# A change to a kernel

A Trainium2 kernel in raw Bass for eight cores. Each change is traced through the code before it is run; then its result is given, and at the end why.

## The inputs

From the reference program:

~~~python
D_MODEL = 1024
BATCH = 8
SEQ = 2048
DEPTH = 1
DEC_BATCH = 128
DEC_SEQ = 8
PAST_LEN = 16384
PAGE_SIZE = 128
MIX_WIDTH = D_MODEL
CONV_DIM = MIX_WIDTH // 2
CONV_GROUPS = 8
CONV_K = 3
HEADS_B = 8
HEAD_DIM_B = (MIX_WIDTH - CONV_DIM) // HEADS_B
CHUNK_DIM = HEADS_B * HEAD_DIM_B
CHUNK = 128
D_FF = ((8 * D_MODEL // 3 + 127) // 128) * 128
PLE_DIM = 256
IN_COLS = 3 * CONV_DIM + 2 * CHUNK_DIM
EPS = 1e-6
kernel_name = "hymba_conv_gmlp_macaron_step"
def setup_inputs(seed: int = 0) -> dict:
    key = jax.random.key(seed)
    ks = iter(jax.random.split(key, 40))
    f32 = jnp.float32
    def nrm(shape, scale):
        return jax.random.normal(next(ks), shape, f32) * scale
    def gain(shape):
        return 1.0 + 0.05 * jax.random.normal(next(ks), shape, f32)
    d = {}
    d["x_prompt"] = nrm((BATCH, SEQ, D_MODEL), 1.0)
    d["x_sample"] = nrm((DEC_BATCH, DEC_SEQ, D_MODEL), 1.0)
    d["p_prompt"] = nrm((DEPTH, BATCH, SEQ, PLE_DIM), 1.0)
    d["p_sample"] = nrm((DEPTH, DEC_BATCH, DEC_SEQ, PLE_DIM), 1.0)
    d["state_conv"] = nrm((DEPTH, DEC_BATCH, CONV_K - 1, CONV_DIM), 1.0)
    d["ffn1_pre_g"] = gain((DEPTH, D_MODEL))
    d["ffn1_post_g"] = gain((DEPTH, D_MODEL))
    d["ffn1_w_gate"] = nrm((DEPTH, D_MODEL, D_FF), D_MODEL ** -0.5)
    d["ffn1_w_up"] = nrm((DEPTH, D_MODEL, D_FF), D_MODEL ** -0.5)
    d["ffn1_w_down"] = nrm((DEPTH, D_FF, D_MODEL), D_FF ** -0.5)
    d["mix_pre_g"] = gain((DEPTH, D_MODEL))
    d["mix_post_g"] = gain((DEPTH, D_MODEL))
    d["w_in"] = nrm((DEPTH, D_MODEL, IN_COLS), D_MODEL ** -0.5)
    d["conv_w"] = nrm((DEPTH, CONV_K, CONV_DIM), CONV_K ** -0.5)
    d["v_norm_g"] = gain((DEPTH, HEADS_B, HEAD_DIM_B))
    d["w_s"] = nrm((DEPTH, HEADS_B, CHUNK, CHUNK), CHUNK ** -0.5)
    d["b_s"] = 1.0 + nrm((DEPTH, HEADS_B, CHUNK), 0.1)
    d["out_g_a"] = gain((DEPTH, CONV_DIM))
    d["out_g_b"] = gain((DEPTH, CHUNK_DIM))
    d["w_out"] = nrm((DEPTH, MIX_WIDTH, D_MODEL), MIX_WIDTH ** -0.5)
    d["ffn2_pre_g"] = gain((DEPTH, D_MODEL))
    d["ffn2_post_g"] = gain((DEPTH, D_MODEL))
    d["ffn2_w_gate"] = nrm((DEPTH, D_MODEL, D_FF), D_MODEL ** -0.5)
    d["ffn2_w_up"] = nrm((DEPTH, D_MODEL, D_FF), D_MODEL ** -0.5)
    d["ffn2_w_down"] = nrm((DEPTH, D_FF, D_MODEL), D_FF ** -0.5)
    d["ple_w_gate"] = nrm((DEPTH, D_MODEL, D_MODEL), D_MODEL ** -0.5)
    d["ple_w_proj"] = nrm((DEPTH, PLE_DIM, D_MODEL), PLE_DIM ** -0.5)
    d["ple_post_g"] = gain((DEPTH, D_MODEL))
    return d
~~~

## The kernel

This version passes the check below. Parts that the changes do not touch are left out, as marked.

~~~python
import numpy as np
import concourse.bass as bass
import concourse.mybir as mybir
from concourse.bass_utils import run_bass_kernel_spmd
F32 = mybir.dt.float32
BF16 = mybir.dt.bfloat16
AF = mybir.ActivationFunctionType
ALU = mybir.AluOpType
AX = mybir.AxisListType
NCORES = 8
D = 1024
FF = 2816
NFF = 22
SEQ = 2048
NSAMP = 128
NTOK = SEQ + NSAMP
WMAX = 1152
PLE = 256
EPS = 1e-6
NSLOT = 8
SLOT_EL = 4096
NFILL = 44
BIGF = 13824
G1POST, GMPRE, GMPOST, G2PRE, G2POST, GPLE = range(6)
NGAIN = 6
CW, CGV, CGA, CGB, CG1 = 0, 12, 16, 20, 24
NGC = 32
_COLLECT = None
_USED = None
class Ev:
    __slots__ = ("sem", "val", "key", "idx")
    def __init__(self, sem, val, key, idx=None):
        self.sem, self.val, self.key, self.idx = sem, val, key, idx
def _flat(evs, out):
    for e in evs:
        if e is None:
            continue
        if isinstance(e, (list, tuple)):
            _flat(e, out)
        else:
            out.append(e)
    return out
class Eng:
    def __init__(self, nc, e, name):
        self.e, self.name = e, name
        self.sem = nc.alloc_semaphore("sem_" + name)
        self.n = 0
        self.idx = 0
        self.seen = {}
    def wait(self, *evs):
        best = {}
        for ev in _flat(evs, []):
            if ev.key not in best or best[ev.key].val < ev.val:
                best[ev.key] = ev
        for ev in best.values():
            if self.seen.get(ev.key, 0) >= ev.val:
                continue
            self.e.wait_ge(ev.sem, ev.val)
            self.seen[ev.key] = ev.val
            if _COLLECT is not None and ev.idx is not None:
                _COLLECT.add((ev.key, ev.idx))
    def mark(self, ins):
        self.idx += 1
        if _USED is not None and (self.name, self.idx) not in _USED:
            return Ev(self.sem, self.n, self.name, self.idx)
        self.n += 1
        ins.then_inc(self.sem, 1)
        return Ev(self.sem, self.n, self.name, self.idx)
class DmaSem:
    def __init__(self, nc, name):
        self.sem = nc.alloc_semaphore(name)
        self.name = name
        self.n = 0
    def add(self, ins):
        self.n += 16
        ins.then_inc(self.sem, 16)
        return Ev(self.sem, self.n, self.name)
class Bank:
    def __init__(self, ap):
        self.t = ap
        self.free = []
class Pass:
    def __init__(self, idx, rows, tiles, sample):
        self.idx, self.rows, self.tiles, self.sample = idx, rows, tiles, sample
        self.nb = len(rows)
    def tile_of(self, b):
        return [ti for ti in range(len(self.tiles)) if b in self.blocks(ti)][0]
    def blocks(self, ti):
        c0, w = self.tiles[ti]
        return list(range(c0 // 128, (c0 + w) // 128))
PASSES = [
# ... lines 92 to 94 left out
def build_program():
    nc = bass.Bass("TRN2", target_bir_lowering=False)
    def din(name, shape):
        return nc.dram_tensor(name, list(shape), F32, kind="ExternalInput").ap()
    def dout(name, shape):
        return nc.dram_tensor(name, list(shape), F32, kind="ExternalOutput").ap()
    x_d = din("x", [NTOK, D])
    xT_d = din("xT", [128, 8 * NTOK])
# ... lines 103 to 111 left out
    y_d = dout("y", [NTOK, D])
# ... lines 113 to 116 left out
    SP = Eng(nc, nc.sync, "sp")
    PE = Eng(nc, nc.tensor, "pe")
    ACT = Eng(nc, nc.scalar, "act")
    DVE = Eng(nc, nc.vector, "dve")
    POOL = Eng(nc, nc.gpsimd, "pool")
    h_t = nc.alloc_sbuf_tensor("h", [128, 9, D], F32)
    nT_t = nc.alloc_sbuf_tensor("nT", [128, 8, WMAX], BF16)
    big_t = nc.alloc_sbuf_tensor("big", [128, 2 * BIGF], BF16)
    ring_t = nc.alloc_sbuf_tensor("ring", [128, NSLOT, SLOT_EL], BF16)
    gain_t = nc.alloc_sbuf_tensor("gains", [128, 3, D], F32)
    zsc_t = nc.alloc_sbuf_tensor("zsc", [128, 2, D], F32)
    sg_t = nc.alloc_sbuf_tensor("sg", [128, 2, 512], F32)
    nbr_t = nc.alloc_sbuf_tensor("nbr", [128, 2, 8, 128], BF16)
    ones_t = nc.alloc_sbuf_tensor("ones", [128, 128], BF16)
    wmT_t = nc.alloc_sbuf_tensor("wmT", [128, 8, 128], BF16)
    wmTs_t = nc.alloc_sbuf_tensor("wmTs", [128, 8, 128], BF16)
    bbc_t = nc.alloc_sbuf_tensor("bbc", [128, 4, 128], F32)
    gc_t = nc.alloc_sbuf_tensor("gc", [128, NGC], F32)
    st_t = nc.alloc_sbuf_tensor("st", [128, 16, 4], F32)
    sv_t = nc.alloc_sbuf_tensor("sv", [128, 4, 3, 8], F32)
    carry_t = nc.alloc_sbuf_tensor("carry", [128, 4, 2], F32)
    sct_t = nc.alloc_sbuf_tensor("sct", [128, 4, 32], F32)
    ncv_t = sct_t
    bigf = big_t[:].bitcast(F32)
    hmid = big_t[:, 0:NFF * WMAX].rearrange("p (j s) -> p j s", j=NFF)
    ZR, YAB, MIXO = 0, 4608, 9216
    pT_v = bigf[:, 12672:12672 + 1152].bitcast(BF16).rearrange("p (k s) -> p k s", k=2)
    def nb(b, j0):
        return hmid[:, j0:j0 + 8, b * 128:(b + 1) * 128]
    def gb(b):
        i = b % 6
        return zsc_t[:, i - 4, :] if i >= 4 else bigf[:, 1024 * i:1024 * (i + 1)]
    ps = [nc.alloc_psum_tensor("ps%d" % i, [128, 1024], F32) for i in range(4)]
    banks = [Bank(ps[i // 2][:, 512 * (i % 2):512 * (i % 2) + 512]) for i in range(8)]
    rot = {"n": 0}
    def take(b):
        assert b.free is not None
        PE.wait(b.free)
        b.free = None
        return b
    def get_bank():
        i = rot["n"] % 8
        rot["n"] += 1
        return take(banks[i])
    def get_pair():
        i = (rot["n"] + 1) // 2 % 4
        rot["n"] = 2 * i + 2
        return ps[i], take(banks[2 * i]), take(banks[2 * i + 1])
    def mm_group(out_ap, pairs, wait=None, kwait=None):
        PE.wait(wait)
        n = len(pairs)
        ins = None
        for i, (l, r) in enumerate(pairs):
            if kwait is not None:
                PE.wait(kwait[i])
            ins = nc.tensor.matmul(out_ap, l, r, start=(i == 0), stop=(i == n - 1))
        return PE.mark(ins)
    def act(wait, **kw):
        ACT.wait(wait)
        return ACT.mark(nc.scalar.activation(**kw))
    def stt(wait, out, in0, scalar, in1, op0=ALU.mult, op1=ALU.mult):
        DVE.wait(wait)
        return DVE.mark(nc.vector.scalar_tensor_tensor(out=out, in0=in0, scalar=scalar, in1=in1, op0=op0, op1=op1))
    def tt(wait, out, in0, in1, op):
        DVE.wait(wait)
        return DVE.mark(nc.vector.tensor_tensor(out=out, in0=in0, in1=in1, op=op))
    def copy_v(wait, out, in_):
        DVE.wait(wait)
        return DVE.mark(nc.vector.tensor_copy(out, in_))
    slot_sem = [[DmaSem(nc, "slot%d_%d" % (i, hf)) for hf in range(2)] for i in range(NSLOT)]
    slot_rel = [None] * NSLOT
    fill_ev = {}
    wr = {"issued": 0, "used": 0, "limit": 2 * NFILL, "owed": 0}
    MAXFLY = 3
    FULL, HALF = SLOT_EL, SLOT_EL // 2
    FILL_W = [FULL] * 16 + [HALF] + [FULL] * 5 + [FULL] * 2 + [FULL] * 16 + [HALF] + [FULL] * 2 + [HALF]
    assert len(FILL_W) == NFILL
    def issue_next():
        f = wr["issued"]
        if f >= 2 * NFILL:
            return
        if f >= wr["limit"]:
            wr["owed"] += 1
            return
        s = f % NSLOT
        POOL.wait(slot_rel[s], fill_ev.get(f - MAXFLY))
        ev = []
        for o in range(0, FILL_W[f % NFILL], HALF):
            ev.append(slot_sem[s][o // HALF].add(
                nc.gpsimd.dma_start(out=ring_t[:, s, o:o + HALF], in_=w_d[f % NFILL, :, o:o + HALF])))
        fill_ev[f] = ev
        wr["issued"] += 1
    def hold_fills(n=0):
        wr["limit"] = wr["issued"] + n
    def pay_owed(wait, limit=2 * NFILL):
        POOL.wait(wait)
        wr["limit"] = limit
        n, wr["owed"] = wr["owed"], 0
        for _ in range(n):
            issue_next()
    def release(f, ev):
        slot_rel[f % NSLOT] = ev
        issue_next()
    def next_fill():
        f = wr["used"]
        wr["used"] += 1
        return f, fill_ev[f]
    def slot(f, kw, n):
        return ring_t[:, f % NSLOT, 0:kw * n].rearrange("p (k n) -> p k n", k=kw)
    gain_sem = [DmaSem(nc, "gain%d" % i) for i in range(3)]
    gain_ev = {}
    def gain_load(i, wait=None):
        if i >= 2 * NGAIN:
            return
        SP.wait(wait)
        gain_ev[i] = gain_sem[i % 3].add(nc.sync.dma_start(
            out=gain_t[:, i % 3, :], in_=gain_d[i % NGAIN:i % NGAIN + 1, :].broadcast_to([128, D])))
    def gain(i):
        return gain_t[:, i % 3, :]
    st_n = {"i": 0}
    def rstd_of(src, junk, wait, n, c=1.0):
        e = st_n["i"] % 16
        st_n["i"] += 1
        s = st_t[:, e, :]
        e1 = act(wait, out=junk, in_=src, func=AF.Square, accum_out=s[:, 0:1])
        e2 = act([e1], out=s[:, 1:2], in_=s[:, 0:1], func=AF.Ln, bias=c * EPS, scale=c / n)
        e3 = act([e2], out=s[:, 2:3], in_=s[:, 1:2], func=AF.Exp, scale=-0.5)
        return s[:, 2:3], e3
    nT_ev = {}
    t_sem = [DmaSem(nc, "t%d" % i) for i in range(2)]
    t_ev = [None, None]
    t_n = {"i": 0}
    def turn_buffer():
        i = t_n["i"] % 2
        return nbr_t[:, i, :, :], t_ev[i]
    def turn(b, src, wait):
        i = t_n["i"] % 2
        t_n["i"] += 1
        SP.wait(wait, t_ev[1 - i])
        nT_ev[b] = t_ev[i] = t_sem[i].add(
            nc.sync.dma_start(out=nT_t[:, :, b * 128:(b + 1) * 128], in_=src, transpose=True))
    h_ev = {}
    def pre(b, gi, dst, junk_wait=None):
        r, e3 = rstd_of(h_t[:, b, :], dst, [h_ev[b], junk_wait], D)
        e = stt([e3, gain_ev[gi]], dst, h_t[:, b, :].rearrange("p (k s) -> p k s", k=8), r,
                gain(gi).rearrange("p (k s) -> p k s", k=8))
        return e
    pc = {"ev": None}
    def pchain(ins):
        pc["ev"] = POOL.mark(ins)
        POOL.wait(pc["ev"])
        return pc["ev"]
    CB = 10368
    wst_v = bigf[:, CB:CB + 1024].rearrange("p (h s) -> p h s", h=8)
    wss_v = bigf[:, CB + 1024:CB + 1088].rearrange("p (h s) -> p h s", h=8)
    mask_v = bigf[:, CB + 1088:CB + 1216]
    mbd_v = bigf[:, CB + 1216:CB + 1344]
    h_sem = [DmaSem(nc, "h%d" % b) for b in range(9)]
    xt_sem = [DmaSem(nc, "xt%d" % i) for i in range(3)]
    hflat = h_t[:].rearrange("p b d -> p (b d)")
    XT = {(0, ti): hflat[:, 8 * c0:8 * (c0 + w)] for ti, (c0, w) in enumerate(PASSES[0].tiles)}
    XT[1, 0] = bigf[:, 8192:12288]
    XT[1, 1] = bigf[:, 4096:8192]
    xt_ev = {}
    def xt_load(P, ti, wait=None):
        c0, w = P.tiles[ti]
        SP.wait(wait)
        o = 8 * (c0 if P.idx == 0 else WMAX + c0)
        xt_ev[P.idx, ti] = xt_sem[ti].add(nc.sync.dma_start(out=XT[P.idx, ti], in_=xT_d[:, o:o + 8 * w]))
    def x_load(P, b, wait=None):
        SP.wait(wait)
        h_ev[b] = h_sem[b].add(nc.sync.dma_start(out=h_t[:, b, :], in_=x_d[P.rows[b]:P.rows[b] + 128, :]))
    c_sem = DmaSem(nc, "consts")
    gc_sem = DmaSem(nc, "gcol")
    xt_load(PASSES[0], 0)
    ev_gc = gc_sem.add(nc.sync.dma_start(out=gc_t[:], in_=gcol_d))
    xt_load(PASSES[0], 1)
    ev_ones = pchain(nc.gpsimd.memset(ones_t[:], 1.0 / 512.0))
    pchain(nc.gpsimd.memset(mask_v, 1.0))
    pchain(nc.gpsimd.affine_select(out=mask_v, in_=mask_v, compare_op=ALU.is_ge, fill=0.0, base=0,
                                   pattern=[[1, 128]], channel_multiplier=-1))
    mbd3 = mbd_v.rearrange("p (q s) -> p q s", q=16)
    pchain(nc.gpsimd.memset(mbd_v, 1.0))
    pchain(nc.gpsimd.affine_select(out=mbd3, in_=mbd3, compare_op=ALU.is_ge, fill=0.0, base=0,
                                   pattern=[[-8, 16], [0, 8]], channel_multiplier=1))
    pchain(nc.gpsimd.affine_select(out=mbd3, in_=mbd3, compare_op=ALU.is_ge, fill=0.0, base=7,
                                   pattern=[[8, 16], [0, 8]], channel_multiplier=-1))
    pchain(nc.gpsimd.affine_select(out=mbd_v, in_=mbd_v, compare_op=ALU.is_ge, fill=0.0, base=0,
                                   pattern=[[1, 128]], channel_multiplier=-1))
    for _ in range(2):
        issue_next()
    ev_pc = pchain(nc.gpsimd.memset(carry_t[:], 0.0))
    xt_load(PASSES[0], 2, [ev_pc])
    while wr["issued"] < NSLOT:
        issue_next()
    act([ev_ones], out=st_t[:, 0, 0:1], in_=ones_t[:, 0:1], func=AF.Ln)
    def warm_up(n):
        PE.wait(ev_ones, banks[7].free)
        for _ in range(n):
            ins = nc.tensor.matmul(banks[7].t[:, 0:128], ones_t[:], ones_t[:], start=True, stop=True)
        banks[7].free = PE.mark(ins)
    warm_up(110)
    const = {}
    def const_loads():
        c_sem.add(nc.sync.dma_start(out=wst_v, in_=wsT_d))
        c_sem.add(nc.sync.dma_start(out=wss_v, in_=wsS_d))
        c_sem.add(nc.sync.dma_start(out=sct_t[:], in_=sc_d))
        for hf in range(2):
            const["ev"] = c_sem.add(nc.sync.dma_start(out=bbc_t[64 * hf:64 * hf + 64, :, :],
                                                      in_=bs_d[hf:hf + 1, :, :].broadcast_to([64, 4, 128])))
    def late_consts():
        const["wm"] = tt([ev_pc, const["ev"]], wmT_t[:], wst_v, mask_v.unsqueeze(1).broadcast_to([128, 8, 128]),
                         ALU.mult)
        const["wms"] = tt([ev_pc, const["ev"]], wmTs_t[:].rearrange("p h (q t) -> p h q t", q=16),
                          wss_v.unsqueeze(2).broadcast_to([128, 8, 16, 8]),
                          mbd3.unsqueeze(1).broadcast_to([128, 8, 16, 8]), ALU.mult)
    def gcol(i):
        return gc_t[:, i:i + 1]
    sg_free = [None, None]
    sgc = {"i": 0}
    hm = {}
    def gu_unit(P, f, fev, j0, ti, guard, hook=None):
        c0, w = P.tiles[ti]
        cols = slice(c0, c0 + w)
        evl = None
        for jj in range(2):
# ... lines 343 to 348 left out
            evg = mm_group(bg.t[:, 0:w], [(wg[:, k, :], nT_t[:, k, cols]) for k in range(8)],
                           wait=[fev[jj], [nT_ev[b] for b in P.blocks(ti)] if kw is None else None], kwait=kw)
            bu = get_bank()
            evl = mm_group(bu.t[:, 0:w], [(wu[:, k, :], nT_t[:, k, cols]) for k in range(8)])
# ... lines 353 to 361 left out
    def gu_stage(P, heads, guard, hooks=None, order=None):
        hooks = hooks or {}
        hd = [next_fill() for _ in range(heads)]
        evl = None
        nt = len(P.tiles)
        for s, ti in order or [(s, ti) for ti in range(nt) for s in range(heads)]:
            f, fev = hd[s]
            evl = gu_unit(P, f, fev, 2 * s, ti, guard, hooks.get((s, ti)))
            if ti == nt - 1:
                release(f, evl)
        for s in range(heads, NFF // 2):
            f, fev = next_fill()
            for ti in range(nt):
                evl = gu_unit(P, f, fev, 2 * s, ti, guard, hooks.get((s, ti)))
            release(f, evl)
    xn_ev = {}
    xstat_ev = {}
    def x_sq_at(P, ti):
        c0, w = P.tiles[ti]
        if (P.idx, ti) == (1, 0):
            return bigf[:, 4096:6144].bitcast(BF16).rearrange("p (k s) -> p k s", k=8)
        return nT_t[:, :, c0:c0 + w]
    def x_square(P, ti, wait=None):
        c0, w = P.tiles[ti]
        sqt = x_sq_at(P, ti)
        X = XT[P.idx, ti].rearrange("p (k s) -> p k s", k=8)
        sq = []
        for i in range(0, 8, 2):
            o = sqt[:, i:i + 2, :]
            if (P.idx, ti) == (0, 0) and i % 4:
                sq.append(tt([xt_ev[P.idx, ti]], o, X[:, i:i + 2, :], X[:, i:i + 2, :], ALU.mult))
            else:
                sq.append(act([xt_ev[P.idx, ti], wait], out=o, in_=X[:, i:i + 2, :], func=AF.Square))
        return sq
    def x_stat(P, ti, sq, dst=None):
        c0, w = P.tiles[ti]
        bank = get_bank()
        sqt = x_sq_at(P, ti)
        PE.wait(ev_ones)
        ins = None
        for k in range(8):
            PE.wait(sq[k // 2])
            ins = nc.tensor.matmul(bank.t[:, 0:w], ones_t[:], sqt[:, k, :], start=(k == 0), stop=(k == 7))
        ev = xstat_ev[P.idx, ti] = PE.mark(ins)
        if dst is None:
            e1 = act([ev], out=bank.t[:, 0:w], in_=bank.t[:, 0:w], func=AF.Ln, bias=EPS, scale=0.5)
            return bank, act([e1], out=bank.t[:, 0:w], in_=bank.t[:, 0:w], func=AF.Exp, scale=-0.5)
        bank.free = e1 = act([ev], out=dst, in_=bank.t[:, 0:w], func=AF.Ln, bias=EPS, scale=0.5)
        return Bank(dst), act([e1], out=dst, in_=dst, func=AF.Exp, scale=-0.5)
    def x_apply(P, ti, bank, e2, wait=None):
        c0, w = P.tiles[ti]
        X = XT[P.idx, ti].rearrange("p (k s) -> p k s", k=8)
        out = []
        DVE.wait(wait)
        for k in range(8):
            out.append(stt([e2, ev_gc], nT_t[:, k, c0:c0 + w], X[:, k, :], gcol(CG1 + k), bank.t[:, 0:w]))
        bank.free = out[-1]
        xn_ev[P.idx, ti] = out
        return out[-1]
    zfree = [None, None]
    def post_stat(b, pair, ev, c, j0):
        pt, lo, hi = pair
        return rstd_of(pt[:].rearrange("p (k s) -> p k s", k=8), nb(b, j0), [ev], D, c)
    def post_apply(b, pair, st, gi):
        pt, lo, hi = pair
        zi = b % 2
        r, e3 = st
        DVE.wait(h_ev[b])
        e = stt([e3, gain_ev[gi], zfree[zi]], zsc_t[:, zi, :], pt[:], r, gain(gi))
        lo.free = hi.free = e
        h_ev[b] = zfree[zi] = tt([e], h_t[:, b, :], h_t[:, b, :], zsc_t[:, zi, :], ALU.add)
        return e
    def proj_block(P, b, nk, lhs, per, fl, wait, release_as_used):
        pair = get_pair()
        pt, lo, hi = pair
        PE.wait(wait)
        ins = None
        if release_as_used:
            for k in range(nk):
                f, fev = fl[k // per]
                PE.wait(fev)
                sv = slot(f, per, 1024) if (k // per) * per + per <= nk else slot(f, nk - (k // per) * per, 1024)
                for o, half in ((lo, 0), (hi, 1)):
                    ins = nc.tensor.matmul(o.t, lhs(k), sv[:, k % per, half * 512:half * 512 + 512],
                                           start=(k == 0), stop=(k == nk - 1))
                if k % per == per - 1 or k == nk - 1:
                    ev = PE.mark(ins)
                    release(f, ev)
            return pair, ev
        for o, half in ((lo, 0), (hi, 1)):
            for k in range(nk):
                f, fev = fl[k // per]
                PE.wait(fev)
                sv = ring_t[:, f % NSLOT, (k % per) * 1024 + half * 512:(k % per) * 1024 + half * 512 + 512]
                ins = nc.tensor.matmul(o.t, lhs(k), sv, start=(k == 0), stop=(k == nk - 1))
        return pair, PE.mark(ins)
    def tok_stage(P, nk, nfl, lhs, wait, gpost, c, lag, j0, pre_fn, hooks=None):
        fl = [next_fill() for _ in range(nfl)]
        pend = None
        for b in range(P.nb):
            last = b == P.nb - 1
            pair, ev = proj_block(P, b, nk, lambda k, b=b: lhs(b, k), 4, fl, wait(b), last)
            if hooks and b in hooks:
                hooks[b](ev)
            st = post_stat(b, pair, ev, c, j0)
            e = post_apply(b, pair, st, gpost)
            if lag == 1:
                pre_fn(b, ev)
            else:
                if pend is not None:
                    pre_fn(*pend)
                pend = (b, ev)
        if pend is not None:
            pre_fn(*pend)
        return e
    vo_sem = DmaSem(nc, "vo")
    gv_sem = DmaSem(nc, "gv")
    o_sem = DmaSem(nc, "small")
    cnt = {"sq": 0, "v": 0, "vn": 0}
    carry = {"ev": ev_pc}
    def mixer(P):
        nt = len(P.tiles)
        wm = max(w for _, w in P.tiles)
        zt = [bigf[:, ZR + i * 4 * (wm + 2):ZR + (i + 1) * 4 * (wm + 2)].rearrange("p (c s) -> p c s", c=4)
              for i in range(2)]
        zs = bigf[:, ZR + 3088:ZR + 3728].rearrange("p (c q s) -> p c q s", c=4, q=16)
        yab = bigf[:, YAB:YAB + 4 * WMAX].rearrange("p (c s) -> p c s", c=4)
        mixo = bigf[:, MIXO:MIXO + 4 * WMAX].rearrange("p (c s) -> p c s", c=4)
        vn = [bigf[:, ZR + 256 * i:ZR + 256 * (i + 1)].bitcast(BF16) for i in range(8)]
        sq = [bigf[:, o:o + 256].bitcast(BF16) for o in [ZR + 2048 + 256 * i for i in range(4)] + [ZR + 4096, ZR + 4352]]
# ... lines 492 to 496 left out
        def proj(f, fev, ti, c):
            c0, w = P.tiles[ti]
            b = get_bank()
            sv = slot(f, 8, 512)
            ev = mm_group(b.t[:, 0:w], [(sv[:, k, c * 128:(c + 1) * 128], nT_t[:, k, c0:c0 + w]) for k in range(8)],
                          wait=[fev, [nT_ev[x] for x in P.blocks(ti)]])
            return b, ev
        def parts(ti):
            c0, w = P.tiles[ti]
            smp = P.sample is not None and P.sample in P.blocks(ti)
            return c0, w, (w - 128 if smp else w), smp
# ... lines 508 to 511 left out
        for ti in range(nt):
# ... lines 513 to 562 left out
            if smp:
                e_ncv = copy_v([zev, ev_zs], ncv_t[:].rearrange("p c (q s) -> p c q s", q=16), zs[:, :, :, 8:10])
                SP.wait(e_ncv)
                o_sem.add(nc.sync.dma_start(out=ncs_d, in_=ncv_t[:].rearrange("p c s -> p (c s)")))
            if ti + 1 < nt:
# ... lines 568 to 572 left out
        if P.idx == 1:
            SP.wait(e_carry)
            o_sem.add(nc.sync.dma_start(out=ncp_d, in_=carry_t[:].rearrange("p c s -> p (c s)")))
        SP.wait(conv_all)
        ev_gv = gv_sem.add(nc.sync.dma_start(out=gvb, in_=gv_d.broadcast_to([128, 512])))
        fV, evV = next_fill()
# ... lines 579 to 588 left out
        norm_ev = {}
        def square(src, w, ev):
            i = cnt["sq"] % 6
            cnt["sq"] += 1
            e = act([ev, sq_free[i]], out=sq[i][:, 0:w], in_=src, func=AF.Square)
            return i, e
        def stat(sqs, w):
            bank = get_bank()
            for c, (i, e) in enumerate(sqs):
                PE.wait(e)
                ins = nc.tensor.matmul(bank.t[:, 0:w], ones_t[:], sq[i][:, 0:w], start=(c == 0), stop=(c == 3))
                sq_free[i] = PE.mark(ins)
            return bank, sq_free[i]
        def rstd_bc(bank, ev, dst, w, wait):
            e1 = act([ev, wait], out=dst[:, 0:w], in_=bank.t[:, 0:w], func=AF.Ln, bias=EPS, scale=1.0)
            bank.free = e1
            return act([e1], out=dst[:, 0:w], in_=dst[:, 0:w], func=AF.Exp, scale=-0.5)
        def vblock(b, vslots, prev):
            bank = get_bank()
            sv = slot(fV, 8, 512)
            ev = mm_group(bank.t, [(nT_t[:, k, b * 128:(b + 1) * 128], sv[:, k, :]) for k in range(8)],
                          wait=[evV, nT_ev[b]])
            i = cnt["v"] % 4
            qi = cnt["v"] % 2
            cnt["v"] += 1
            s = sv_t[:, i, :, :]
            e1 = act([ev, sqv_free[qi]], out=sqv[qi], in_=bank.t, func=AF.Square)
            DVE.wait(e1)
            e2 = DVE.mark(nc.vector.tensor_reduce(out=s[:, 0, :], in_=sqv[qi].rearrange("p (h d) -> p h d", h=8),
                                                  axis=AX.X, op=ALU.add))
# ... lines 619 to 621 left out
            return b, bank, s, e4, ev
        def vfinish(b, bank, s, e4, ev):
            k = cnt["vn"] % 8
            cnt["vn"] += 1
# ... lines 626 to 628 left out
            if b == out_blk:
                e5 = tt(None, vout.rearrange("p (h d) -> p h d", h=8), src, rb, ALU.mult)
                bank.free = e5
                e6 = tt([e5, ev_gv], vout, vout, gvb, ALU.mult)
                SP.wait(e6)
                vo_ev["ev"] = vo_sem.add(nc.sync.dma_start(out=cvs_d if P.sample is not None else cvp_d, in_=vout))
            else:
                bank.free = e
            return k, e
        def norm_stat(ti):
            c0, w = P.tiles[ti]
            par = ti % 2
            return rstd_bc(*stat(y_ev[ti][1], w), zsc_t[:, par, 512:1024], w, rs_free[par])
# ... lines 642 to 654 left out
        for ti in range(nt):
# ... lines 656 to 679 left out
            for c in range(4):
                bank = get_bank()
                ins = None
                for i, b in enumerate(blks):
                    k, e = vs[i]
                    PE.wait(e, const["wms"] if b == P.sample else const["wm"])
                    wmx = wmTs_t if b == P.sample else wmT_t
                    for half in range(2):
# ... lines 688 to 716 left out
        def tail(ev):
            norm_apply(nt - 1, norm_stat(nt - 1))
        return norm_ev, tail, vo_ev["ev"]
    pt_sem = DmaSem(nc, "pT")
    y_sem = [DmaSem(nc, "y%d" % b) for b in range(9)]
    out_ev = {}
    def ple(P, N, base, pT_ev, groups):
        fg = [next_fill() for _ in range(2)]
        fp, evp = next_fill()
        nxt = {"stt": None}
        h_free.clear()
        gate_ev = {}
        xs = {}
        if N is not None:
            pay_owed([nT_ev[P.nb - 1]], NFILL + 1)
        def embed(b, last):
            pair = get_pair()
            pt, lo, hi = pair
            PE.wait(evp, pT_ev)
            ins = None
            for o, half in ((lo, 0), (hi, 1)):
                for k in range(2):
                    sv = ring_t[:, fp % NSLOT, k * 1024 + half * 512:k * 1024 + half * 512 + 512]
                    ins = nc.tensor.matmul(o.t, pT_v[:, k, b * 128:(b + 1) * 128], sv, start=(k == 0), stop=(k == 1))
            ev = PE.mark(ins)
            if last:
                release(fp, ev)
            return pair, ev
        for gi, grp in enumerate(groups):
            lastg = gi == len(groups) - 1
            sig = {}
            emb = {}
            early = N is None and lastg
            if early:
                emb = {b: embed(b, b == grp[-1]) for b in grp}
            for b in grp:
                pair, ev = proj_block(P, b, 8, lambda k, b=b: nT_t[:, k, b * 128:(b + 1) * 128], 4, fg, [nT_ev[b]],
                                      lastg and b == grp[-1])
                gate_ev[b] = ev
                pt, lo, hi = pair
                e = act([ev, gb_guard(b)], out=gb(b), in_=pt[:], func=AF.Sigmoid)
                lo.free = hi.free = e
                sig[b] = e
                if N is not None and b == 2:
                    xs["sq"] = x_square(N, 0, [guards["zsc"]])
                del nT_ev[b]
            zev = {}
            for b in grp:
                pair, ev = emb[b] if early else embed(b, lastg and b == grp[-1])
                pt, lo, hi = pair
                zev[b] = tt([ev, sig[b]], gb(b), pt[:], gb(b), ALU.mult)
                lo.free = hi.free = zev[b]
            if N is not None and gi == 1:
                gain_load(base + NGAIN + GMPRE, [x_apply(N, 0, *xs["st"], [gate_ev[3]])])
            st = {}
            for b in grp:
                st[b] = rstd_of(gb(b), sg_t[:].rearrange("p a s -> p (a s)"), [zev[b]], D)
            if N is not None and gi == 0:
                xs["st"] = x_stat(N, 0, xs["sq"], gain(base + NGAIN + GMPRE)[:, 0:512])
            for b in grp:
                r, e3 = st[b]
                e = stt([e3, gain_ev[base + GPLE]], gb(b), gb(b), r, gain(base + GPLE))
                nxt["stt"] = e
                e = tt([e], gb(b), gb(b), h_t[:, b, :], ALU.add)
                SP.wait(e)
                out_ev[b] = y_sem[b].add(nc.sync.dma_start(out=y_d[P.rows[b]:P.rows[b] + 128, :], in_=gb(b)))
                if N is not None and b < N.nb:
                    h_free[b] = e
            if N is not None and not lastg:
                pay_owed(None, NFILL + 2 + gi)
                if gi == 0:
                    xt_load(N, 1, [xstat_ev[1, 0]])
        gain_load(base + GPLE + 3, [nxt["stt"]])
    guards = {"zsc": None}
    h_free = {}
    def gb_guard(b):
        return [guards["zsc"] if b % 6 >= 4 else None, out_ev.get(b - 6) if b >= 6 else None]
    first = x_stat(PASSES[0], 0, x_square(PASSES[0], 0))
    x_apply(PASSES[0], 0, *first)
    second = x_stat(PASSES[0], 1, x_square(PASSES[0], 1))
    warm_up(40)
    x_apply(PASSES[0], 1, *second)
    nx = {}
    def start_square():
        nx["sq"] = x_square(PASSES[0], 2)
    def start_mid():
        x_apply(PASSES[0], 2, *x_stat(PASSES[0], 2, nx["sq"]))
    def start_loads():
        SP.wait(fill_ev[3], xn_ev[0, 2][-1])
        gain_load(0)
        gain_load(1)
        for b in range(9):
            x_load(PASSES[0], b)
            if b == 2:
                const_loads()
        gain_load(2)
    def next_square():
        nx["sq"] = x_square(PASSES[1], 1)
    def next_mid():
        e = x_apply(PASSES[1], 1, *x_stat(PASSES[1], 1, nx["sq"]))
        SP.wait(e)
        for b in range(PASSES[1].nb):
            x_load(PASSES[1], b, [h_free[b]])
    for P in PASSES:
        base = P.idx * NGAIN
        N = PASSES[P.idx + 1] if P.idx == 0 else None
        def guard1(j, P=P):
            if P.idx == 0:
                return None
            lo, hi = j * 576 // 1024, (j * 576 + 575) // 1024
            evs = [out_ev.get(x + 6 if x < 3 else x) for x in range(lo, hi + 1) if x < 4]
            if hi >= 4:
                evs += [xn_ev[1, 1][-1], xn_ev[1, 0][-1]]
            return evs
        def guard_none(j):
            return None
# ... lines 833 to 838 left out
        xn_ev.clear()
        def pre_mid(gi):
            def f(b, ev_d):
                dst, ev_t = turn_buffer()
                last_pre["ev"] = e = pre(b, gi, dst, [ev_d, ev_t])
                turn(b, dst, e)
            return f
# ... lines 846 to 850 left out
        pay_owed([nT_ev[P.nb - 1]])
        gain_load(base + G2PRE, [last_pre["ev"]])
        gain_load(base + G2POST, [last_pre["ev"]])
        norm_ev, tail, vo_last = mixer(P)
        ACT.wait(vo_last)
        nT_ev.clear()
        tok_stage(P, 8, 2, lambda b, k: nT_t[:, k, b * 128:(b + 1) * 128], lambda b: [norm_ev[b]],
                  base + GMPOST, 1.0, 3, 0, pre_mid(base + G2PRE), {0: tail})
        gain_load(base + GPLE, [last_pre["ev"]])
        gain_load(base + NGAIN + G1POST, [last_pre["ev"]])
        POOL.wait(vo_last, last_pre["ev"])
        w = P.tiles[-1][0] + P.tiles[-1][1]
        pT_ev = None
        for i, r0 in enumerate(sorted(set([P.rows[0]] + ([P.rows[8]] if P.nb == 9 else [])))):
            n = 1024 if i == 0 else 128
            pT_ev = pt_sem.add(nc.gpsimd.dma_start(out=pT_v[:, :, i * 1024:i * 1024 + n], in_=pT_d[:, :, r0:r0 + n]))
        pay_owed([nT_ev[P.nb - 1]])
        gu_stage(P, 3, guard_none)
        hold_fills(1)
        def next_x(ev):
            xt_load(PASSES[1], 0, [ev])
        def cast(b, ev_d):
            dst, ev_t = turn_buffer()
            turn(b, dst, copy_v([h_ev[b], ev_t], dst, h_t[:, b, :].rearrange("p (k s) -> p k s", k=8)))
        nT_ev.clear()
        tok_stage(P, NFF, 6, lambda b, k: hmid[:, k, b * 128:(b + 1) * 128], lambda b, P=P: [hm[P.tile_of(b)]],
                  base + G2POST, 4.0, 1, 0, cast, {8: next_x} if N is not None else None)
        guards["zsc"] = h_ev[P.nb - 1]
        groups = [[0, 1, 2], [3, 4, 5], [6, 7, 8]] if P.nb == 9 else [[0, 1, 2], [3, 4, 5], [6, 7]]
        ple(P, N, base, pT_ev, groups)
        if N is not None:
            pay_owed([xt_ev[1, 1]])
        zfree[0], zfree[1] = out_ev[4], out_ev[5]
    for ds in [o_sem, vo_sem] + y_sem:
        SP.wait(Ev(ds.sem, ds.n, ds.name))
    assert wr["used"] == 2 * NFILL and wr["issued"] == 2 * NFILL
    return nc
def build_two_pass():
    global _COLLECT, _USED
    _COLLECT, _USED = set(), None
    build_program()
    _USED, _COLLECT = _COLLECT, None
    try:
        return build_program()
    finally:
        _USED = None
_CACHE = {}
def kernel(**inputs):
# ... lines 899 to 902 left out
    scv = g("state_conv")[0]
    def cols(v, n):
        return v.reshape(n, 128).T
    gcol = np.concatenate([cols(g("conv_w")[0], 12), cols(g("v_norm_g")[0], 4), cols(g("out_g_a")[0], 4),
                           cols(g("out_g_b")[0], 4), cols(g("ffn1_pre_g")[0], 8)], axis=1)
    gain = np.stack([g("ffn1_post_g")[0], g("mix_pre_g")[0], g("mix_post_g")[0],
                     g("ffn2_pre_g")[0], g("ffn2_post_g")[0], g("ple_post_g")[0]])
    W = np.zeros((NFILL, 128, SLOT_EL), f32)
    def kp(w):
        return w.reshape(w.shape[0] // 128, 128, w.shape[1]).transpose(1, 0, 2)
    def put(f, a):
        W[f, :, 0:a.shape[1] * a.shape[2]] = a.reshape(128, -1)
    def put_gu(f, wg, wu):
        a, b = kp(wg), kp(wu)
        for j in range(NFF):
            o = 2048 * (j % 2)
            W[f + j // 2, :, o:o + 1024] = a[:, :, j * 128:(j + 1) * 128].reshape(128, 1024)
            W[f + j // 2, :, o + 1024:o + 2048] = b[:, :, j * 128:(j + 1) * 128].reshape(128, 1024)
    def put_k4(f, w):
        a = kp(w)
        for s in range(0, a.shape[1], 4):
            put(f + s // 4, a[:, s:s + 4, :])
# ... lines 925 to 935 left out
    shared = {
        "gain": gain, "gcol": gcol, "gv": g("v_norm_g")[0].reshape(1, 512), "w": W,
        "wsT": ws.transpose(2, 0, 1),
        "wsS": np.tile(ws[:, 0:8, 0:8].transpose(2, 0, 1), (16, 1, 1)),
# ... lines 940 to 958 left out
    R = res.results
# ... lines 960 to 969 left out
~~~

## The check

Each version is built for the chip and then run in the instruction-level simulator with its race detector on. The run must end, and the outputs must be finite and agree with the reference within bounds. A version can fail by a data race, a semaphore race, a deadlock, NaN or inf, wrong values, a read of memory that it has not written, or a refusal by the build. The simulator fills memory that was never written with NaN and refuses most reads of bytes that still belong to an earlier tile.

## Change 1, to the kernel above

~~~diff
--- before.py
+++ after.py
@@ -234,14 +234,19 @@
     def gain(i):
         return gain_t[:, i % 3, :]
     st_n = {"i": 0}
-    def rstd_of(src, junk, wait, n, c=1.0):
+    def rstd_of(src, junk, wait, n, c=1.0, stop=False):
         e = st_n["i"] % 16
         st_n["i"] += 1
         s = st_t[:, e, :]
         e1 = act(wait, out=junk, in_=src, func=AF.Square, accum_out=s[:, 0:1])
+        if stop:
+            return s, e1, n, c
+        return rstd_rest((s, e1, n, c))
+    def rstd_rest(a):
+        s, e1, n, c = a
         e2 = act([e1], out=s[:, 1:2], in_=s[:, 0:1], func=AF.Ln, bias=c * EPS, scale=c / n)
         e3 = act([e2], out=s[:, 2:3], in_=s[:, 1:2], func=AF.Exp, scale=-0.5)
-        return s[:, 2:3], e3
+        return s[:, 2:3], e3, e1
     nT_ev = {}
     t_sem = [DmaSem(nc, "t%d" % i) for i in range(2)]
     t_ev = [None, None]
@@ -257,7 +262,7 @@
             nc.sync.dma_start(out=nT_t[:, :, b * 128:(b + 1) * 128], in_=src, transpose=True))
     h_ev = {}
     def pre(b, gi, dst, junk_wait=None):
-        r, e3 = rstd_of(h_t[:, b, :], dst, [h_ev[b], junk_wait], D)
+        r, e3, _ = rstd_of(h_t[:, b, :], dst, [h_ev[b], junk_wait], D)
         e = stt([e3, gain_ev[gi]], dst, h_t[:, b, :].rearrange("p (k s) -> p k s", k=8), r,
                 gain(gi).rearrange("p (k s) -> p k s", k=8))
         return e
@@ -272,25 +277,28 @@
     mask_v = bigf[:, CB + 1088:CB + 1216]
     mbd_v = bigf[:, CB + 1216:CB + 1344]
     h_sem = [DmaSem(nc, "h%d" % b) for b in range(9)]
-    xt_sem = [DmaSem(nc, "xt%d" % i) for i in range(3)]
+    xt_sem = [[DmaSem(nc, "xt%d_%d" % (i, c)) for c in range(4)] for i in range(3)]
     hflat = h_t[:].rearrange("p b d -> p (b d)")
     XT = {(0, ti): hflat[:, 8 * c0:8 * (c0 + w)] for ti, (c0, w) in enumerate(PASSES[0].tiles)}
     XT[1, 0] = bigf[:, 8192:12288]
     XT[1, 1] = bigf[:, 4096:8192]
     xt_ev = {}
-    def xt_load(P, ti, wait=None):
+    def xt_load(P, ti, parts=1, wait=None):
         c0, w = P.tiles[ti]
         SP.wait(wait)
         o = 8 * (c0 if P.idx == 0 else WMAX + c0)
-        xt_ev[P.idx, ti] = xt_sem[ti].add(nc.sync.dma_start(out=XT[P.idx, ti], in_=xT_d[:, o:o + 8 * w]))
+        n = 8 * w // parts
+        ev = [xt_sem[ti][i].add(nc.sync.dma_start(out=XT[P.idx, ti][:, i * n:(i + 1) * n],
+                                                  in_=xT_d[:, o + i * n:o + (i + 1) * n])) for i in range(parts)]
+        xt_ev[P.idx, ti] = [ev[i * parts // 4] for i in range(4)]
     def x_load(P, b, wait=None):
         SP.wait(wait)
         h_ev[b] = h_sem[b].add(nc.sync.dma_start(out=h_t[:, b, :], in_=x_d[P.rows[b]:P.rows[b] + 128, :]))
     c_sem = DmaSem(nc, "consts")
     gc_sem = DmaSem(nc, "gcol")
-    xt_load(PASSES[0], 0)
+    xt_load(PASSES[0], 0, 4)
     ev_gc = gc_sem.add(nc.sync.dma_start(out=gc_t[:], in_=gcol_d))
-    xt_load(PASSES[0], 1)
+    xt_load(PASSES[0], 1, 2)
     ev_ones = pchain(nc.gpsimd.memset(ones_t[:], 1.0 / 512.0))
     pchain(nc.gpsimd.memset(mask_v, 1.0))
     pchain(nc.gpsimd.affine_select(out=mask_v, in_=mask_v, compare_op=ALU.is_ge, fill=0.0, base=0,
@@ -303,10 +311,10 @@
                                    pattern=[[8, 16], [0, 8]], channel_multiplier=-1))
     pchain(nc.gpsimd.affine_select(out=mbd_v, in_=mbd_v, compare_op=ALU.is_ge, fill=0.0, base=0,
                                    pattern=[[1, 128]], channel_multiplier=-1))
-    for _ in range(2):
-        issue_next()
     ev_pc = pchain(nc.gpsimd.memset(carry_t[:], 0.0))
-    xt_load(PASSES[0], 2, [ev_pc])
+    POOL.wait(xt_ev[0, 1][0])
+    issue_next()
+    xt_load(PASSES[0], 2, 1, fill_ev[0][1])
     while wr["issued"] < NSLOT:
         issue_next()
     act([ev_ones], out=st_t[:, 0, 0:1], in_=ones_t[:, 0:1], func=AF.Ln)
@@ -389,9 +397,9 @@
         for i in range(0, 8, 2):
             o = sqt[:, i:i + 2, :]
             if (P.idx, ti) == (0, 0) and i % 4:
-                sq.append(tt([xt_ev[P.idx, ti]], o, X[:, i:i + 2, :], X[:, i:i + 2, :], ALU.mult))
+                sq.append(tt([xt_ev[P.idx, ti][i // 2]], o, X[:, i:i + 2, :], X[:, i:i + 2, :], ALU.mult))
             else:
-                sq.append(act([xt_ev[P.idx, ti], wait], out=o, in_=X[:, i:i + 2, :], func=AF.Square))
+                sq.append(act([xt_ev[P.idx, ti][i // 2], wait], out=o, in_=X[:, i:i + 2, :], func=AF.Square))
         return sq
     def x_stat(P, ti, sq, dst=None):
         c0, w = P.tiles[ti]
@@ -422,14 +430,13 @@
     def post_stat(b, pair, ev, c, j0):
         pt, lo, hi = pair
         return rstd_of(pt[:].rearrange("p (k s) -> p k s", k=8), nb(b, j0), [ev], D, c)
-    def post_apply(b, pair, st, gi):
+    def post_apply(b, pair, ev, st, gi):
         pt, lo, hi = pair
         zi = b % 2
-        r, e3 = st
-        DVE.wait(h_ev[b])
-        e = stt([e3, gain_ev[gi], zfree[zi]], zsc_t[:, zi, :], pt[:], r, gain(gi))
-        lo.free = hi.free = e
-        h_ev[b] = zfree[zi] = tt([e], h_t[:, b, :], h_t[:, b, :], zsc_t[:, zi, :], ALU.add)
+        r, e3, e1 = st
+        e = tt([ev, gain_ev[gi], zfree[zi]], zsc_t[:, zi, :], pt[:], gain(gi), ALU.mult)
+        lo.free = hi.free = [e, e1]
+        h_ev[b] = zfree[zi] = stt([e, e3, h_ev[b]], h_t[:, b, :], zsc_t[:, zi, :], r, h_t[:, b, :], ALU.mult, ALU.add)
         return e
     def proj_block(P, b, nk, lhs, per, fl, wait, release_as_used):
         pair = get_pair()
@@ -461,10 +468,10 @@
         for b in range(P.nb):
             last = b == P.nb - 1
             pair, ev = proj_block(P, b, nk, lambda k, b=b: lhs(b, k), 4, fl, wait(b), last)
+            st = post_stat(b, pair, ev, c, j0)
+            e = post_apply(b, pair, ev, st, gpost)
             if hooks and b in hooks:
                 hooks[b](ev)
-            st = post_stat(b, pair, ev, c, j0)
-            e = post_apply(b, pair, st, gpost)
             if lag == 1:
                 pre_fn(b, ev)
             else:
@@ -742,59 +749,110 @@
             if last:
                 release(fp, ev)
             return pair, ev
+        def store(b, z, cols=slice(0, D)):
+            SP.wait(z)
+            return y_sem[b].add(nc.sync.dma_start(out=y_d[P.rows[b]:P.rows[b] + 128, cols], in_=gb(b)[:, cols]))
+        def gate(b, last):
+            pair, gate_ev[b] = proj_block(P, b, 8, lambda k: nT_t[:, k, b * 128:(b + 1) * 128], 4, fg, [nT_ev[b]], last)
+            del nT_ev[b]
+            return pair
+        def sigmoid(b, pair):
+            pt, lo, hi = pair
+            sig[b] = act([gate_ev[b], gb_guard(b)], out=gb(b), in_=pt[:], func=AF.Sigmoid)
+            lo.free = hi.free = sig[b]
+        def product(b, pair, ev):
+            pt, lo, hi = pair
+            zev[b] = tt([ev, sig[b]], gb(b), pt[:], gb(b), ALU.mult)
+            lo.free = hi.free = zev[b]
+        def finish(b, st):
+            r, e3 = st[0], st[1]
+            e = stt([e3, gain_ev[base + GPLE]], gb(b), gb(b), r, gain(base + GPLE))
+            nxt["stt"] = e
+            e = tt([e], gb(b), gb(b), h_t[:, b, :], ALU.add)
+            out_ev[b] = store(b, e)
+            if N is not None and b < N.nb:
+                h_free[b] = e
+        def last_two(b0, b1):
+            zg = [bigf[:, 4096:4096 + D], bigf[:, 4096 + D:4096 + 2 * D]]
+            junk = bigf[:, 4096 + 2 * D:4096 + 3 * D]
+            gp = gain(base + GPLE)
+            q = st_t[:, st_n["i"] % 16, :]
+            st_n["i"] += 1
+            sigmoid(b0, gate(b0, False))
+            e0, e1 = embed(b0, False), embed(b1, True)
+            product(b0, *e0)
+            r0 = rstd_of(gb(b0), sg_t[:].rearrange("p a s -> p (a s)"), [zev[b0]], D, stop=True)
+            z0 = tt([zev[b0], gain_ev[base + GPLE]], zg[0], gb(b0), gp, ALU.mult)
+            pt, lo, hi = get_pair()
+            pe, plo, phi = e1[0]
+            half = []
+            for o, cols in ((lo, slice(0, 512)), (hi, slice(512, D))):
+                PE.wait(nT_ev[b1], fg[0][1], fg[1][1])
+                ins = None
+                for k in range(8):
+                    f = fg[k // 4][0]
+                    o0 = (k % 4) * 1024 + cols.start
+                    ins = nc.tensor.matmul(o.t, nT_t[:, k, b1 * 128:(b1 + 1) * 128],
+                                           ring_t[:, f % NSLOT, o0:o0 + 512], start=(k == 0), stop=(k == 7))
+                half.append((cols, PE.mark(ins)))
+            for f, _ in fg:
+                release(f, half[1][1])
+            z1 = []
+            sq = []
+            for i, (cols, ev) in enumerate(half):
+                es = act([ev, gb_guard(b1)], out=gb(b1)[:, cols], in_=pt[:, cols], func=AF.Sigmoid)
+                ez = tt([es, e1[1]], gb(b1)[:, cols], pe[:, cols], gb(b1)[:, cols], ALU.mult)
+                z1.append(tt([ez], zg[1][:, cols], gb(b1)[:, cols], gp[:, cols], ALU.mult))
+                if i == 0:
+                    sq.append(act([ez], out=junk[:, cols], in_=gb(b1)[:, cols], func=AF.Square, accum_out=q[:, 0:1]))
+                    sq.append(act([sq[0]], out=q[:, 0:1], in_=q[:, 0:1], func=AF.Copy, bias=EPS, scale=1.0 / D))
+                else:
+                    r, e3, _ = rstd_rest(r0)
+                    sq.append(act([ez], out=junk[:, cols], in_=gb(b1)[:, cols], func=AF.Square, accum_out=q[:, 1:2]))
+            lo.free = hi.free = es
+            plo.free = phi.free = ez
+            e4 = act([sq], out=q[:, 2:3], in_=q[:, 1:2], func=AF.Ln, bias=q[:, 0:1], scale=1.0 / D)
+            e5 = act([e4], out=q[:, 3:4], in_=q[:, 2:3], func=AF.Exp, scale=-0.5)
+            e = stt([e3, z0], gb(b0), zg[0], r, h_t[:, b0, :], ALU.mult, ALU.add)
+            out_ev[b0] = store(b0, e)
+            for i, (cols, _) in enumerate(half):
+                e = stt([e5, z1[i]], gb(b1)[:, cols], zg[1][:, cols], q[:, 3:4], h_t[:, b1, cols], ALU.mult, ALU.add)
+                out_ev[b1] = store(b1, e, cols)
+            nxt["stt"] = e
+        sig, zev = {}, {}
         for gi, grp in enumerate(groups):
             lastg = gi == len(groups) - 1
-            sig = {}
-            emb = {}
-            early = N is None and lastg
-            if early:
-                emb = {b: embed(b, b == grp[-1]) for b in grp}
+            if N is None and lastg:
+                last_two(*grp)
+                break
             for b in grp:
-                pair, ev = proj_block(P, b, 8, lambda k, b=b: nT_t[:, k, b * 128:(b + 1) * 128], 4, fg, [nT_ev[b]],
-                                      lastg and b == grp[-1])
-                gate_ev[b] = ev
-                pt, lo, hi = pair
-                e = act([ev, gb_guard(b)], out=gb(b), in_=pt[:], func=AF.Sigmoid)
-                lo.free = hi.free = e
-                sig[b] = e
-                if N is not None and b == 2:
-                    xs["sq"] = x_square(N, 0, [guards["zsc"]])
-                del nT_ev[b]
-            zev = {}
-            for b in grp:
-                pair, ev = emb[b] if early else embed(b, lastg and b == grp[-1])
-                pt, lo, hi = pair
-                zev[b] = tt([ev, sig[b]], gb(b), pt[:], gb(b), ALU.mult)
-                lo.free = hi.free = zev[b]
+                pair = gate(b, lastg and b == grp[-1])
+                if N is not None and b == 3:
+                    xs["st"] = x_stat(N, 0, xs["sq"], gain(base + NGAIN + GMPRE)[:, 0:512])
+                    xt_load(N, 1, 1, [xstat_ev[1, 0]])
+                sigmoid(b, pair)
+            if N is not None and gi == 0:
+                xs["sq"] = x_square(N, 0, [guards["zsc"]])
             if N is not None and gi == 1:
                 gain_load(base + NGAIN + GMPRE, [x_apply(N, 0, *xs["st"], [gate_ev[3]])])
-            st = {}
             for b in grp:
-                st[b] = rstd_of(gb(b), sg_t[:].rearrange("p a s -> p (a s)"), [zev[b]], D)
-            if N is not None and gi == 0:
-                xs["st"] = x_stat(N, 0, xs["sq"], gain(base + NGAIN + GMPRE)[:, 0:512])
+                pair, ev = embed(b, lastg and b == grp[-1])
+                product(b, pair, ev)
+            st = {b: rstd_of(gb(b), sg_t[:].rearrange("p a s -> p (a s)"), [zev[b]], D) for b in grp}
             for b in grp:
-                r, e3 = st[b]
-                e = stt([e3, gain_ev[base + GPLE]], gb(b), gb(b), r, gain(base + GPLE))
-                nxt["stt"] = e
-                e = tt([e], gb(b), gb(b), h_t[:, b, :], ALU.add)
-                SP.wait(e)
-                out_ev[b] = y_sem[b].add(nc.sync.dma_start(out=y_d[P.rows[b]:P.rows[b] + 128, :], in_=gb(b)))
-                if N is not None and b < N.nb:
-                    h_free[b] = e
+                finish(b, st[b])
             if N is not None and not lastg:
                 pay_owed(None, NFILL + 2 + gi)
-                if gi == 0:
-                    xt_load(N, 1, [xstat_ev[1, 0]])
         gain_load(base + GPLE + 3, [nxt["stt"]])
     guards = {"zsc": None}
     h_free = {}
     def gb_guard(b):
         return [guards["zsc"] if b % 6 >= 4 else None, out_ev.get(b - 6) if b >= 6 else None]
     first = x_stat(PASSES[0], 0, x_square(PASSES[0], 0))
+    warm_up(70)
     x_apply(PASSES[0], 0, *first)
     second = x_stat(PASSES[0], 1, x_square(PASSES[0], 1))
-    warm_up(40)
+    warm_up(16)
     x_apply(PASSES[0], 1, *second)
     nx = {}
     def start_square():
@@ -868,7 +926,7 @@
         gu_stage(P, 3, guard_none)
         hold_fills(1)
         def next_x(ev):
-            xt_load(PASSES[1], 0, [ev])
+            xt_load(PASSES[1], 0, 1, [ev])
         def cast(b, ev_d):
             dst, ev_t = turn_buffer()
             turn(b, dst, copy_v([h_ev[b], ev_t], dst, h_t[:, b, :].rearrange("p (k s) -> p k s", k=8)))
~~~

### Trace

1. The hunks in order.
 - `rstd_of` gains `stop`; its tail becomes `rstd_rest`, which returns three values (`st_t`). `pre` unpacks three.
 - `xt_sem` becomes 3×4; `xt_load` gets `parts` before `wait`, and `xt_ev` becomes a list of four.
 - The start-up order changes: the POOL fills wait on `xt_ev[0, 1][0]`, and tile 2 waits on `fill_ev[0][1]`.
 - `x_square` waits per pair of k.
 - `post_apply` is now `tt` (PSUM × gain) and then `stt` with `r`; the banks are freed by `[e, e1]`. It touches `zsc_t`, `h_t` and the PSUM pairs.
 - In `tok_stage` the hook runs after `post_stat` and `post_apply`.
 - `ple` gets helpers and `last_two`, and `x_stat`, `xt_load(N, 1)` and `x_apply` move. The `warm_up` counts change, and `next_x` passes `parts`.

2. Loads. Tile 0 with parts=4 has n = 2w, which is two k rows, and `ev[i * 4 // 4]` is part i. With parts=2, n = 4w and the indices are 0,0,1,1. With parts=1 they are all 0. `x_square` with i = 0,2,4,6 reads rows i and i+1 and waits on entry i // 2, so it covers exactly its part. `x_apply` reads all of X after `e2`, which follows the eight matmuls of `x_stat` that wait for every `sq`. `pay_owed([xt_ev[1, 1]])` passes nested lists, which `_flat` opens. Pass 1 reuses `xt_sem[0][0]` and `xt_sem[1][0]` (16 to 32) long after their first use was waited for. Nothing is wrong here.

3. Start-up. Could SP and POOL block each other? POOL waits on tile 1, which SP has already issued; SP then waits on fill 0, which POOL issues next. `FILL_W[0]` is FULL, so `fill_ev[0]` has two entries and index 1 exists. The dropped `ev_pc` wait on SP protected no bytes of tile 2, which lies in `h_t`; `late_consts` and `carry` keep `ev_pc`. There is no cycle.

4. Warm-ups. `warm_up(70)` writes bank 7 while `first` holds bank 0. `PE.wait(ev_ones, banks[7].free)` covers it, and the bank gets a new free event. The DVE reads of bank 0 are untouched.

5. `post_apply`, first question: which engines read the pair at once? Previously `stt([e3, ...], ..., pt[:], r, ...)` followed the Square through `e3`. Now `e = tt([ev, gain_ev[gi], zfree[zi]], zsc_t[:, zi, :], pt[:], gain(gi), ALU.mult)` waits on the PE mark `ev`, `gain_ev[gi]` and `zfree[zi]`, none of which covers the Square. The ACT instruction `e1 = act(wait, out=junk, in_=src, ...)` also waits on `ev` and reads the same two banks on the same partitions. Neither waits for the other. The Trainium skill's PSUM page says that a ScalarE read and a VectorE read of one bank and quadrant at the same time collide, reads against reads included, and mostly return wrong data. Freeing with `[e, e1]` protects only the next PE write. This is an unordered pair on every block of every `tok_stage`; whether the detector counts two reads is not shown.

6. `post_apply`, its second half. `stt([e, e3, h_ev[b]], h_t..., zsc_t[:, zi, :], r, h_t..., ALU.mult, ALU.add)` computes pt·gain·r + h, which is the same value as before. The in-place output has the shape and step of its input. Block b+2 overwrites `zsc_t[:, zi]` after `zfree[zi]`, the event of this `stt`. Within `tok_stage` alone `zsc_t` is safe.

7. The moved hook: who else uses `zsc_t`? The mixer's last norm runs as `{0: tail}`. `tail` calls `norm_stat(nt - 1)`, which is `rstd_bc(*stat(y_ev[ti][1], w), zsc_t[:, par, 512:1024], w, rs_free[par])` with `par = ti % 2`. Pass 0 has three tiles (`xt_load(PASSES[0], 2, ...)`), so ti = 2 and par = 0. The bytes are `zsc_t[:, 0, 512:1024]`, written by two ACT instructions and then read in `norm_apply` (body left out).
 Block 0 has `zi = 0`, so `post_apply` uses all of `zsc_t[:, 0, :]`.
 - Before: the hook came first. ACT wrote the rstd, DVE read it in `norm_apply`, and the `post_apply` write followed on the same DVE queue.
 - After: ACT queues Square, Ln, Exp for block 0, then the Ln of `rstd_bc` into `zsc_t[:, 0, 512:]`. DVE queues the `tt` writing `zsc_t[:, 0, :]`, then the `stt` reading it.

8. Does anything order that ACT Ln after the DVE `stt`? It waits on `[ev, wait]`.
 - `ev` is the PE mark of `stat`, whose matmuls wait for y squares created in the mixer, plus a bank from `get_bank`. That bank is not in block 0's pair, which `proj_block` has just taken; an older event frees it.
 - `wait` is `rs_free[0]`. Its assignments are left out. Nothing printed puts block 0's new event into it.
 - In the printed lines `zfree[0]`, set by the new `stt`, is waited on under that name only by `post_apply`.
 The DVE `stt` itself waits for `e3`, the Exp directly before this Ln on ACT. Unless a left-out line puts the `stt`'s event into `rs_free[0]`, DVE may read `zsc_t[:, 0, 512:1024]` while ACT writes it. The DVE `tt` write would then likewise be unordered against the Ln. This would be a write against a read of the same SBUF bytes.

9. Pass 1 for comparison. `XT` has two tiles, so the last ti is 1 and par = 1; block 0 uses zi = 0, so there is no overlap. Block 1's `tt` comes after `norm_apply` on DVE. The overlap belongs to pass 0 only, and pass 0 runs first. The other hook, `next_x`, only issues a load after block 8's PE mark, and its move alters no bytes.

10. `ple` in pass 0. `x_stat` for the next pass now sits after gate 3 and before its sigmoid. `get_bank` takes a bank beyond gate 3's pair, and group 0's `sigmoid` and `product` calls freed all pairs, so the assertion in `take` holds. Its `dst` is gain slot 7 % 3 = 1, last read by FFN2's `tt`, which precedes `guards["zsc"]`; the squares wait on that. `xt_load(N, 1, ...)` waits for `xstat_ev[1, 0]`, after PE has read the squares at 4096:6144. `x_apply` waits for `gate_ev[3]` before it overwrites columns 0 to 511. All closed.

11. `last_two(6, 7)`. It takes four pairs (gate 6, embed 6, embed 7, gate 7), all freed earlier. `zg` and `junk` lie at bigf 4096 to 7168, over dead `hmid`; DVE reaches them after `embed`'s PE mark and after `sig[b0]` from ACT, which cover PE reads and the Square junk up to 4608. The sigmoid of half 0 reads `lo` while PE writes `hi`, a different bank. `q` holds sum0/D + EPS in column 0 and sum1 in column 1; the Ln with `bias=q[:, 0:1]` gives the mean square plus EPS. The two stores of block 7 raise `y_sem[7]` from 16 to 48, and the final wait asks for the total. `gain_load(14)` returns at once. No fault appears.

12. Weighing. The build should finish, and the waits form no cycle. Two pairs that may be unordered stand. Step 5 leaves ACT and DVE reading one PSUM pair together, from the first `tok_stage`. Step 8 may leave ACT writing `zsc_t[:, 0, 512:1024]` while DVE reads it in pass 0. Both belong to the race class, and the second, if it is unordered, is a plain write against a read that would be flagged even if two PSUM reads are tolerated. Wrong values could follow, but a race report should come first. The remaining doubt is the unseen assignment of `rs_free`. The forecast is a data race.

Verdict before the run: it fails with a data race (chance of passing: 8 in 100).

### Result

The version failed with a data race.

~~~text
PsumBankConflict: PSUM bank conflict (core 0): DVE READ(ps0) and the earlier Activation READ(ps0) both use PSUM bank 0, partitions 0-31, and nothing orders them: the earlier instruction is Activation instruction #84 and engine DVE is only synchronized with Activation instructions through #83.
Prior Instruction I-2144 : ACT Activation out=[dt.bfloat16@big_set+16128:[[27648, 128], [1152, 8], [1, 128]], dt.float32@st_set:[[64, 128], [1, 1]]] in=[dt.float32@ps0_set:[[1024, 128], [1, 1024]], 0, 1, 0] func=ActivationFunctionType.Square  update:S[sem_act]++1
Current Instruction I-2151 : DVE TensorTensor out=[dt.float32@zsc_set:[[2048, 128], [1, 1024]]] in=[dt.float32@ps0_set:[[1024, 128], [1, 1024]], dt.float32@gains_set:[[3072, 128], [1, 1024]]] op=AluOpType.mult  update:S[sem_dve]++1
~~~

## Trying a fix

Step 5: I-2151 is the DVE `tt`, I-2144 the Square (#84) on ps0; DVE knows only #83. The `tt` must wait for `e1`. The moved hook needs its place before `post_stat`: block 0's `tt` overwrites `zsc_t[:, 0, 0:512]` before `norm_apply` reads it, and junk over `sq[1]` and `sq[3]` before `tail` reads them.

~~~diff
--- before.py
+++ after.py
@@ -435,5 +435,5 @@
         zi = b % 2
         r, e3, e1 = st
-        e = tt([ev, gain_ev[gi], zfree[zi]], zsc_t[:, zi, :], pt[:], gain(gi), ALU.mult)
+        e = tt([e1, gain_ev[gi], zfree[zi]], zsc_t[:, zi, :], pt[:], gain(gi), ALU.mult)
         lo.free = hi.free = [e, e1]
         h_ev[b] = zfree[zi] = stt([e, e3, h_ev[b]], h_t[:, b, :], zsc_t[:, zi, :], r, h_t[:, b, :], ALU.mult, ALU.add)
@@ -469,8 +469,8 @@
             last = b == P.nb - 1
             pair, ev = proj_block(P, b, nk, lambda k, b=b: lhs(b, k), 4, fl, wait(b), last)
+            if hooks and b in hooks:
+                hooks[b](ev)
             st = post_stat(b, pair, ev, c, j0)
             e = post_apply(b, pair, ev, st, gpost)
-            if hooks and b in hooks:
-                hooks[b](ev)
             if lag == 1:
                 pre_fn(b, ev)
~~~

`e1` completes after `ev`, so the two reads of each pair become ordered, while the product still needs neither Ln nor Exp. With the hook first, `tail` consumes its squares and its ACT writes precede block 0's Square, hence its `tt`. The waits add no cycle. The remaining risk is a hidden fault in `ple`: the moved `x_stat`, or `last_two` with its half stores and its Copy with a bias. Passing is likely. Chance of passing: 86 in 100.

The patched version passed the check.

The run confirms both hunks together; neither was tested alone, and the patched version was not run on a chip. Waiting on `e1` cures the bank fault but gives up the overlap of Square and `tt`; making the Square wait for the `tt` would also order them. Returning the hook undoes that part of the change. Its two reasons rest partly on left-out lines (`y_ev`, `rs_free`, `norm_apply`), and no run shows either.

## Why change 1 failed

Two engines that touch one bank and quadrant must be ordered, reads against reads included. The message and the Trainium skill's PSUM page agree on it; a ScalarE read beside a VectorE read raised the collision error there and mostly returned wrong data, so a chip can be harmed too wherever the two reads overlap in time. Before the change the DVE read waited for `e3`, the Exp that follows the Square through `e1` and `e2`.

The trace in hindsight. Step 5 decided it. Its doubt "whether the detector counts two reads is not shown" is settled: it does.

Steps 7 and 8 named a second possible fault over `zsc_t`. No run shows it, and the Ln is in fact ordered: the left-out `rs_free` is `zfree` itself, so it waits for block 0's `stt`; the overwrite of `zsc_t[:, 0, 0:512]` before `norm_apply` reads it remains. The patched version restores the hook order, so block 0's `zsc_t` write again comes after `norm_apply` on DVE. Step 12 ranked both in one class and expected the `zsc_t` pair to be flagged even if two PSUM reads were tolerated; the PSUM pair was the one reported. Steps 7 to 12 missed a further likely overlap that the moved hook makes in both passes, and step 12 counts only two unordered pairs: block 0's Square writes its junk over parts of `sq[1]` and `sq[3]`, while the matmuls of `tail` may still have to read squares there. This too rests on left-out lines.

To carry over. When a VectorE read of a PSUM tile is moved earlier by swapping its wait, check that it is still ordered, one way or the other, against every access by another engine to the same bank and quadrant, even where both only read. When a hook moves across such code, list the scratch buffers both sides use.
